# A change to a kernel

A Trainium2 kernel in raw Bass. Each change is traced through the code before it is run; then its result is given, and at the end why.

## The inputs

From the reference program:

~~~python
D_MODEL = 2048
BATCH = 1
SEQ = 256
DEPTH = 1
DEC_BATCH = 8
DEC_SEQ = 8
PAST_LEN = 2048
PAGE_SIZE = 128
N_HEADS = 16
N_KV = 4
HPG = N_HEADS // N_KV
HEAD_DIM = 64
ROPE_DIM = HEAD_DIM // 4
ROPE_THETA = 500000.0
BLOCK = 64
N_SEL = 16
WINDOW = 512
Q_BLOCK = 16
RW_HEADS = 16
RW_HEAD = 64
RW_DIM = RW_HEADS * RW_HEAD
LORA_W = 64
LORA_A = 64
LN_X_EPS = 64e-5
D_FF = 5632
CONV_W = 3
NORM_EPS = 1e-6
ATT_DIM = N_HEADS * HEAD_DIM
KV_COLS = 2 * N_KV * HEAD_DIM
SHIFT_COLS = 3 * RW_DIM + LORA_W + LORA_A
PROJ_SIZES = (ATT_DIM, KV_COLS, KV_COLS, KV_COLS, 3 * N_HEADS, SHIFT_COLS, 2 * D_MODEL)
RWKV_SIZES = (RW_DIM, RW_DIM, RW_DIM, LORA_W, LORA_A)
PROJ_COLS = ATT_DIM + 3 * KV_COLS + 3 * N_HEADS + SHIFT_COLS + 2 * D_MODEL
NEG = -1e30
kernel_name = 'nsa_rwkv7_convffn_hybrid_step'
~~~

The reference program's inputs, by name, type and shape:

~~~text
x_prompt: float32 [1, 256, 2048]
x_sample: float32 [8, 8, 2048]
cache_kv_cmp: float32 [1, 160, 128, 2, 4, 64]
cache_kv_sel: float32 [1, 160, 128, 2, 4, 64]
page_table: int32 [8, 16]
cache_kv_win: float32 [1, 8, 512, 2, 4, 64]
state_wkv: float32 [1, 8, 16, 64, 64]
state_shift: float32 [1, 8, 3200]
state_conv: float32 [1, 8, 2, 11264]
norm1_g: float32 [1, 2048]
w_in: float32 [1, 2048, 9904]
q_gain: float32 [1, 64]
k_gains: float32 [1, 3, 64]
w_cmp: float32 [1, 2, 64, 64]
mu_shift: float32 [1, 3200]
w0: float32 [1, 1024]
w_lora_w: float32 [1, 64, 1024]
a0: float32 [1, 1024]
w_lora_a: float32 [1, 64, 1024]
k_k: float32 [1, 1024]
k_a: float32 [1, 1024]
r_k: float32 [1, 1024]
ln_x_w: float32 [1, 1024]
ln_x_b: float32 [1, 1024]
w_branch_a: float32 [1, 1024, 2048]
w_branch_b: float32 [1, 1024, 2048]
w_out: float32 [1, 2048, 2048]
norm2_g: float32 [1, 2048]
w_up: float32 [1, 2048, 11264]
conv_w: float32 [1, 3, 11264]
conv_b: float32 [1, 11264]
w_down: float32 [1, 5632, 2048]
~~~

## The kernel

This version passes the check below. Parts that the changes do not touch are left out, as marked.

~~~python
from contextlib import ExitStack
import numpy as np
import concourse.bass as bass
from concourse import mybir
F32 = mybir.dt.float32
F32R = mybir.dt.float32r
I32 = mybir.dt.int32
ALU = mybir.AluOpType
ACT = mybir.ActivationFunctionType
AX = mybir.AxisListType
ds = bass.ds
DM = 2048
T = 256
DB = 8
TS = 8
# ... lines 16 to 19 left out
HPG = NH // NKV
# ... lines 21 to 23 left out
BLOCK = 64
NSEL = 16
WIN = 512
# ... lines 27 to 29 left out
DFF = 5632
EPS = 1e-6
NEG = -1e30
P = 128
NS = DB * TS
NT = T + NS
# ... lines 36 to 39 left out
C_SHIFT = C_GATE + 3 * NH
C_MERGE = C_SHIFT + SHIFT
KD = DM // P
NPG = PAST // PAGE
NBLK = PAST // BLOCK
TOK = [(0, 128), (128, 128), (256, 64)]
NP_BLK = T // BLOCK
CH = 16
WORK = 18680
RING = KD * NT + 3 * 4096
# ... lines 50 to 89 left out
    for size, top in ((CH, 128), (TS, 64)):
# ... lines 91 to 113 left out
        self.sem, self.names, self.cursor = sem, list(names), 0
    def done(self, name, ins):
        assert self.names[self.cursor] == name, (self.names[self.cursor], name)
        self.cursor += 1
        ins.then_inc(self.sem, 1)
    def turn(self):
        assert self.cursor == len(self.names), self.names[self.cursor:]
        self.cursor = 0
    def start(self, eng):
        eng.sem_inc(self.sem, 1)
    def at(self, name, turn=0):
# ... lines 125 to 129 left out
        self.eng, self.sem, self.n, self.base, self.before = eng, sem, 0, 0, None
# ... lines 131 to 140 left out
        self.base, self.n, self.before = 0, self.before + self.per * turns, None
class Parts:
    SLOTS, KG, COLS = 4, 4, 256
    def __init__(self, nc, scope, sems, name, granules):
        def sb(part, dt):
            return scope.enter_context(nc.sbuf_tensor(f"{name}_{part}", [P, self.SLOTS, self.KG, self.COLS], dt))
        self.nc = nc
        self.raw, self.hi, self.lo = sb("raw", F32), sb("hi", F32R), sb("lo", F32R)
        self.landed, self.rounded, self.split, self.used = sems["landed"], sems["rounded"], sems["split"], sems["used"]
        self.first = sems["count"]
        sems["count"] += granules
    def start_split(self, dve):
        if self.first == 0:
            dve.sem_inc(self.split, self.SLOTS)
    def start_use(self, pe):
        if self.first == 0:
            pe.sem_inc(self.used, self.SLOTS)
    def load(self, sp, at, j, src, n=256, before_dma=None):
        sp.wait_ge(self.split, at + (self.first + j + 1))
        if before_dma is not None:
            before_dma(sp)
        sp.dma_start(self.raw[:, j % 4, :, 0:n], src).then_inc(self.landed[j % 4], 16)
    def round(self, act, at, j, n=256):
        act.wait_ge(self.landed[j % 4], at * 4 + 16 * ((self.first + j) // 4 + 1))
        act.wait_ge(self.used, at + (self.first + j + 1))
        self.nc.scalar.copy(self.hi[:, j % 4, :, 0:n], self.raw[:, j % 4, :, 0:n]).then_inc(self.rounded, 1)
    def cut(self, dve, at, j, n=256):
        dve.wait_ge(self.rounded, at + (self.first + j + 1))
        self.nc.vector.tensor_tensor(self.lo[:, j % 4, :, 0:n], self.raw[:, j % 4, :, 0:n],
                                     self.hi[:, j % 4, :, 0:n].bitcast(F32), ALU.subtract).then_inc(self.split, 1)
    def ready(self, pe, at, j):
        pe.wait_ge(self.split, at + (self.first + j + 1 + self.SLOTS))
    def done(self, eng, at, j):
        eng.wait_ge(self.used, at + (self.first + j + 1 + self.SLOTS))
def build_layer(nc, a, o):
    top = ExitStack()
    with top:
        _layer(nc, a, o, top)
def _layer(nc, a, o, top):
    def sb(name, shape, dt=F32):
        return top.enter_context(nc.sbuf_tensor(name, shape, dt))
    def sem(name):
        return top.enter_context(nc.semaphore(name))
    def settled(eng):
        eng.sem_inc(passed, 1)
    const_in = sem("const_in")
    passed = sem("passed")
    cst = sb("cst", [P, NCONST])
    vecs = sb("vecs", [P, NVEC])
    conv = sb("conv", [P, 4, 88])
    gains = sb("gains", [P, 4, HD])
# ... lines 192 to 198 stand in the diff
    def ring_of(scope, name):
        return scope.enter_context(nc.sbuf_tensor(name, [P, RING], F32))[:, :]
    bank = [top.enter_context(nc.psum_tensor(f"bank{i}", [P, 512], F32)) for i in range(8)]
    def const(name, *shape):
        at, n = CONST[name]
        v = cst[:, at:at + n]
        if len(shape) == 2:
            v = v.rearrange("p (a b) -> p a b", b=shape[1])
        if len(shape) == 3:
            v = v.rearrange("p (a b c) -> p a b c", b=shape[1], c=shape[2])
        return v
    def vec(name, t):
        return vecs[:, VEC[name][0] + t:VEC[name][0] + t + 1]
    class Carve:
# ... lines 213 to 226 left out
    ident = const("ident")
    win_stores = sem("win_stores")
    def three_passes(out, wh, wl, xh, xl, weights_first, first, last):
        for n, (wp, xp) in enumerate(((wh, xh), (wh, xl), (wl, xh)) if weights_first else ((wh, xh), (wl, xh), (wh, xl))):
            lhs, rhs = (wp, xp) if weights_first else (xp, wp)
            ins = nc.tensor.matmul(out, lhs, rhs, start=first and n == 0, stop=last and n == 2)
        return ins
    def tile_pair(pe, parts, at, j, banks, nL, cols=(0, 1)):
# ... lines 235 to 240 left out
        last.then_inc(parts.used, 1)
    def norm_full(dve, k, full, gain, rstd, normed, lowered):
        if k >= 2:
            dve.wait_ge(lowered, k - 1)
        nc.vector.scalar_tensor_tensor(out=full[:, k % 2, :], in0=xT[:, k, :], scalar=vec(gain, k), in1=rstd,
                                       op0=ALU.mult, op1=ALU.mult).then_inc(normed, 1)
    def norm_low(dve, k, full, nL, halved, lowered):
        dve.wait_ge(halved, k + 1)
        nc.vector.tensor_tensor(nL[:, k, :], full[:, k % 2, :], nH[:, k, :].bitcast(F32), ALU.subtract).then_inc(lowered, 1)
    def norm_parts(dve, full, nL, gain, rstd, normed, halved, lowered):
        for k in range(KD):
            norm_full(dve, k, full, gain, rstd, normed, lowered)
            if k:
                norm_low(dve, k - 1, full, nL, halved, lowered)
        norm_low(dve, KD - 1, full, nL, halved, lowered)
    def norm_high(act, full, normed, halved):
        for k in range(KD):
            act.wait_ge(normed, k + 1)
            nc.scalar.copy(nH[:, k, :], full[:, k % 2, :]).then_inc(halved, 1)
    parts_sems = dict(landed=[sem(f"parts_landed{s}") for s in range(Parts.SLOTS)], rounded=sem("parts_rounded"),
                      split=sem("parts_split"), used=sem("parts_used"), count=0)
    products = ExitStack()
    nL = low_part(products, "n_lo_qkv")
    def load_and_norm():
# ... lines 265 to 268 left out
        sq = w(2, NT)
        rms = w(NT)
        rstd = w(NT)
        grow = w(4 * HD)
        full = w(2, NT)
        vec_in, x_in = sem("vec_in"), sem("x_in")
        vec_t, vec_got, x_t, x_got = sem("vec_t"), sem("vec_got"), sem("x_t"), sem("x_got")
        squared, summed, rooted, inverted, normed, halved, lowered = (
# ... lines 277 to 279 left out
            def _(sp):
                sp.dma_start(cst[:, :], a["shape_constants"]).then_inc(const_in, 16)
                for t, (t0, n) in enumerate(TOK):
                    src = a["x_prompt"][0, t0:t0 + n, :] if t < 2 else a["x_sample"].rearrange("b t d -> (b t) d")
                    sp.dma_start(xin[0:n, t, :], src).then_inc(x_in, 16)
# ... lines 285 to 342 left out
    def project_qkv():
# ... lines 344 to 347 left out
        parts = Parts(nc, products, parts_sems, "qkv", 44)
        made, taken, cleared, low_out = sem("qkv_made"), sem("qkv_taken"), sem("qkv_cleared"), sem("qkv_low_out")
        norm_sq, rooted, ready, stored = sem("qkv_sq"), sem("qkv_root"), sem("qkv_ready"), sem("qkv_stored")
        wv = a["w_in"].rearrange("l (k p) c -> p (l k) c", p=P)
# ... lines 352 to 355 left out
        with nc.Block() as block:
            @block.sync
            def _(sp):
                def store_rows(j):
# ... lines 360 to 362 left out
                    for t, (t0, n) in enumerate(TOK):
                        src = pkv[0:n, t, ATT + j * KVC:ATT + (j + 1) * KVC]
                        if t < 2:
                            dst = o["kv_%s_prompt" % name][0, 0, t0:t0 + n].rearrange("t c g d -> t (c g d)")
                            sp.dma_start(dst, src).then_inc(stored, 16)
                        elif name != "win":
                            dst = o["kv_%s_sample" % name].rearrange("l b t c g d -> (l b t) (c g d)")
                            sp.dma_start(dst, src).then_inc(stored, 16)
                        else:
                            for b in range(DB):
                                dst = o["kv_win_sample"][0, b, WIN - TS:WIN].rearrange("t c g d -> t (c g d)")
# ... lines 374 to 422 left out
            def _(pool):
                nc.gpsimd.memset(pkv[64:P, 2, :], 0.0).then_inc(cleared, 1)
                pool.dma_start(low_dram, nL[:, :, :]).then_inc(low_out, 16)
                pool.wait_ge(low_out, 16)
# ... lines 427 to 470 left out
    def prompt_setup():
# ... lines 472 to 477 left out
        zeroed, q_t, q_got, multiplied, sum_made, sum_got, kct, kcgot = (
            sem(f"ps_{n}") for n in ("zeroed", "q_t", "q_got", "mult", "sum_made", "sum_got", "kct", "kcgot"))
        with nc.Block() as block:
# ... lines 481 to 537 left out
            def _(pool):
                for t, (t0, n) in enumerate(TOK):
                    for gp in range(2):
                        src = pkv[0:n, t, gp * 512:gp * 512 + 512].rearrange("p (e h d) -> p h e d", e=2, d=HD)
                        dst = qp[0:n, t, gp * 512:gp * 512 + 512].rearrange("p (h e d) -> p h e d", e=2, d=HD)
                        nc.gpsimd.tensor_copy(dst, src).then_inc(permuted, 1)
                nc.gpsimd.memset(qrows[:, :, :, :], 0.0).then_inc(zeroed, 1)
            @block.vector
            def _(dve):
                dve.wait_ge(kc_in, 32)
                for t in range(2):
                    shape = [P, 2, NKV, HD]
                    nc.vector.tensor_tensor(prod[:, t, :].rearrange("p (c g d) -> p c g d", c=2, d=HD),
                                            pkv[:, t, ATT:ATT + KVC].rearrange("p (c g d) -> p c g d", c=2, d=HD),
                                            wcmp.unsqueeze(2).to_broadcast(shape), ALU.mult).then_inc(multiplied, 1)
# ... lines 553 to 556 left out
    def prompt_attention():
# ... lines 558 to 564 left out
        S = v(2, 2, T)
# ... lines 566 to 580 left out
        turned, copied = sem("pa_turned"), sem("pa_copied")
# ... lines 582 to 584 left out
        with nc.Block() as block:
# ... lines 586 to 672 left out
            def _(dve):
# ... lines 674 to 677 left out
                with dve.Fori(0, HPG) as h:
# ... lines 679 to 687 left out
                    for e in range(2):
                        ps = bank[2 + e][:, 0:32].rearrange("p (a e b c) -> p a e b c", a=2, e=2, b=2)[:, :, e]
                        dst = sc.rearrange("p (a e b) c -> p a e b c", e=2, b=2)[:, :, e]
# ... lines 691 to 707 left out
                    def out(u):
# ... lines 709 to 717 left out
                        dst = orow[:, qi, :].rearrange("p (g h d) -> p g h d", h=HPG, d=HD)[:, 2 * gp + e, ds(h, 1), :].rearrange("p a d -> p (a d)")
# ... lines 719 to 728 left out
    def sample_attention():
# ... lines 730 to 738 left out
        S = v2(PAST + TS)
# ... lines 740 to 746 left out
        slot = dict(s0=pages[0], s1=pages[1], s2=pages[2], s3=pages[3], w=pages[4], c0=pages[5], c1=more[0], c2=more[1], c3=more[2])
        landed = {n: sem(f"sa_landed_{n}") for n in slot}
# ... lines 749 to 759 left out
        with nc.Block() as block:
            @block.sync
            def _(sp):
                cmp_, sel_ = (a[n][0].rearrange("n t c g d -> n t (c g d)") for n in ("cache_kv_cmp", "cache_kv_sel"))
                def load(name, cache, b):
                    for j in range(4):
                        page = sp.value_load(table[0:1, ds(b * NPG + (4 * int(name[1]) + j), 1)].bitcast(I32), min_val=0, max_val=cache.shape[0] - 1)
                        sp.dma_start(slot[name][:, j:j + 1, :], cache[ds(page, 1), :, :].rearrange("n t c -> t n c")).then_inc(landed[name], 16)
# ... lines 768 to 1020 left out
    nL = low_part(products, "n_lo_shift")
# ... lines 1022 to 1033 left out
        ub = v(4, 1 + T + DB * (TS + 1))
        parts = Parts(nc, products, parts_sems, "shift", 52)
        taken, low_in = sem("sh_taken"), sem("sh_low_in")
        prev_in, prev_t, prev_got = sem("sh_prev_in"), sem("sh_prev_t"), sem("sh_prev_got")
        mixed, kept, zeroed = sem("sh_mixed"), sem("sh_kept"), sem("sh_zeroed")
        last_t, last_got, last_out = sem("sh_last_t"), sem("sh_last_got"), sem("sh_last_out")
        wv = a["w_in"].rearrange("l (k p) c -> p (l k) c", p=P)[:, :, C_SHIFT:C_MERGE]
# ... lines 1041 to 1090 left out
                def take_chunk(i, c):
                    parts.done(act, i * 16, 4 * c + 3)
                    for g in (2 * c, 2 * c + 1):
                        act.wait_ge(mixed, i * 8 + (g + 1))
                        act.wait_ge(kept, i * 8 + (g + 1))
                        take(g % 4, g % 4, prevT[:, ds(i * 8 + g, 1), :].rearrange("p a b -> p b a"))
                def turn(i, first):
                    for c in range(4):
                        for g in range(4 * c, 4 * c + 4):
                            parts.round(act, i * 16, g)
                        if c:
                            take_chunk(i, c - 1)
                        elif not first:
                            take_chunk(i - 1, 3)
# ... lines 1105 to 1152 left out
                def turn(i, first):
                    for c in range(4):
                        for g in range(4 * c, 4 * c + 4):
                            parts.cut(dve, i * 16, g)
                        if c:
                            mix_chunk(i, c - 1)
                        elif not first:
                            mix_chunk(i - 1, 3)
# ... lines 1161 to 1176 left out
        lora_in, tanhed, made, taken = sem("lr_in"), sem("lr_tanh"), sem("lr_made"), sem("lr_taken")
        with nc.Block() as block:
            @block.sync
            def _(sp):
                sp.dma_start(lora[0:64, :], a["w_lora_w"][0]).then_inc(lora_in, 16)
                sp.dma_start(lora[64:128, :], a["w_lora_a"][0]).then_inc(lora_in, 16)
# ... lines 1183 to 1194 left out
            def _(act):
                nc.scalar.activation(th[0:64, :], z[0:64, 24, :], ACT.Tanh).then_inc(tanhed, 1)
                for g in range(16):
                    t, e = g // 2, g % 2
                    act.wait_ge(made, g + 1)
                    nc.scalar.activation((rate if e else decay_in)[:, t, :], bank[g % 4][:, 0:NT], ACT.Sigmoid,
                                         bias=vec("a0" if e else "w0", t)).then_inc(taken, 1)
    low_rank()
    def recurrence():
        PAD = 3 * P
        v = Carve(ringflat)
        lw, lg, kk0, kk, k2, bb, bon, tmp = (v(NT) for _ in range(8))
        before, to_end = v(NT), v(NT)
# ... lines 1208 to 1219 left out
        S = v2(17, HD)
# ... lines 1221 to 1252 left out
        zeroed = sem("rw_zeroed")
# ... lines 1254 to 1260 left out
        with nc.Block() as block:
            @block.sync
            def _(sp):
                sp.sem_inc(state_out, 1)
                def load(p):
                    sp.wait_ge(PE2.sem, PE2.before(p))
                    for e in range(2):
                        src = a["state_wkv"][0, :, ds(p * 2 + e, 1), :, :].rearrange("b h v k -> v (b h) k")
                        sp.dma_start(srows[0:64, :, e * HD:(e + 1) * HD], src).then_inc(state_in, 16)
                def store(p):
                    sp.wait_ge(AC.sem, AC.at("out_p", p))
                    for e in range(2):
                        dst = o["wkv_prompt"][0, 0, ds(p * 2 + e, 1), :, :].rearrange("h v k -> v h k")
                        sp.dma_start(dst, orows[0:64, 0:1, e * HD:(e + 1) * HD]).then_inc(state_out, 16)
                        dst = o["wkv_sample"][0, :, ds(p * 2 + e, 1), :, :].rearrange("b h v k -> v (b h) k")
# ... lines 1276 to 1283 left out
            def _(pe):
# ... lines 1285 to 1294 left out
                def rows(p, n):
                    q, j = n // 3, n % 3
                    if n == 0:
                        pe.wait_ge(DV2.sem, DV2.at("ready", p))
# ... lines 1299 to 1464 left out
            def _(act):
# ... lines 1466 to 1479 left out
                def rows(p):
# ... lines 1481 to 1732 left out
    nL = low_part(products, "n_lo_merge")
    w = Carve(work, 8 * NT)
    mT = w(KD, NT)
    def merge():
# ... lines 1737 to 1739 left out
        parts = Parts(nc, products, parts_sems, "merge", 64)
        landed = [sem(f"mg_landed{i}") for i in range(2)]
        low_in, multiplied, gated, merged = sem("mg_low_in"), sem("mg_multiplied"), sem("mg_gated"), sem("mg_merged")
        wi = a["w_in"].rearrange("l (k p) c -> p (l k) c", p=P)[:, :, C_MERGE:]
        branch = [a[n].rearrange("l (k p) c -> p (l k) c", p=P) for n in ("w_branch_a", "w_branch_b")]
        with nc.Block() as block:
# ... lines 1746 to 1756 left out
            def _(pool):
                pool.dma_start(nL[:, :, :], low_dram).then_inc(low_in, 16)
            @block.tensor
            def _(pe):
# ... lines 1761 to 1763 left out
                with pe.Fori(0, 8) as i:
                    for s, src in enumerate((oT, yT)):
# ... lines 1766 to 1768 left out
                        pe.wait_ge(landed[s], i * 16 + 16)
                        for h in range(2):
# ... lines 1771 to 1773 left out
                            last.then_inc(multiplied, 1)
            @block.scalar
            def _(act):
# ... lines 1777 to 1781 left out
                def turn(i, first):
# ... lines 1783 to 1786 left out
                    for g in range(4, 8):
                        parts.round(act, i * 8, g)
                    gate(i, 0)
                act.sem_inc(gated, 4)
                turn(0, True)
                with act.Fori(1, 8) as i:
# ... lines 1793 to 1795 left out
            def _(dve):
                dve.sem_inc(merged, 2)
                parts.start_split(dve)
                own = Chain(dve, sem("mg_dve"))
                def merge_turn(i):
                    own.body(i, 4)
                    for h in range(2):
                        for s in range(2):
                            dve.wait_ge(gated, i * 4 + (2 * s + h + 1 + 4))
                            dve.wait_ge(multiplied, i * 4 + (2 * s + h + 1 + 4))
                            own(nc.vector.tensor_tensor(pr[:, 2 * s + h, :], sg[:, 2 * s + h, :], bank[4 + 2 * s + h][:, 0:NT], ALU.mult))
                        nc.vector.tensor_tensor(mT[:, ds(i * 2 + h, 1), :].rearrange("p a t -> p (a t)"), pr[:, h, :], pr[:, 2 + h, :], ALU.add).then_inc(merged, 1)
                    dve.wait_ge(merged, i * 2 + 4)
                def turn(i, first):
                    for g in range(4):
                        parts.cut(dve, i * 8, g)
                    if not first:
                        merge_turn(i - 1)
                    for g in range(4, 8):
                        parts.cut(dve, i * 8, g)
                turn(0, True)
                with dve.Fori(1, 8) as i:
                    turn(i, False)
# ... lines 1819 to 1839 stand in the diff
                        k = c % 2 * 8
                        sp.dma_start(slots[:, c], wv[:, k:k + 8, ds(i * 512 + c // 2 * 256, 256)]).then_inc(landed[c], 16)
# ... lines 1842 to 1847 stand in the diff
                        for h in range(2):
                            g = c // 2 * 2 + h
                            if c % 2 == 0:
                                pe.wait_ge(added, i * 4 + (g + 1))
                            for k in range(8):
                                last = nc.tensor.matmul(bank[g][:, 0:NT], slots[:, c, k, h * P:(h + 1) * P], mT[:, c % 2 * 8 + k, :],
                                                        start=c % 2 == 0 and k == 0, stop=c % 2 == 1 and k == 7)
                        last.then_inc(used, 1)
                pe.wait_ge(added, KD + 4)
                for k in range(KD):
                    pe.wait_ge(squared, k + 1)
                    nc.tensor.matmul(bank[0][:, 0:NT], const("ones"), sq[:, k % 2, :], start=k == 0, stop=k == KD - 1).then_inc(summed, 1)
            @block.vector
            def _(dve):
                dve.sem_inc(added, 4)
                with dve.Fori(0, 4) as i:
                    for g in range(4):
                        dve.wait_ge(used, i * 4 + (2 * (g // 2) + 2 + 4))
                        x = xT[:, ds(i * 4 + g, 1), :].rearrange("p a t -> p (a t)")
                        nc.vector.tensor_tensor(x, x, bank[g][:, 0:NT], ALU.add).then_inc(added, 1)
                dve.wait_ge(added, KD + 4)
                for k in range(KD):
                    if k >= 2:
# ... lines 1871 to 1904 stand in the diff
            return x[:, lo:lo + T], s[:, :, lo:lo + TS]
# ... lines 1906 to 1926 stand in the diff
                    for s in range(2):
                        for q in range(4):
                            last = nc.tensor.transpose(bank[6 + s][0:2 + 2 * DB, q * P:(q + 1) * P], tails[:, 4 * s + q, :], ident)
                    last.then_inc(turned, 1)
                def turn(i, first):
# ... lines 1932 to 1956 stand in the diff
                    for s in range(2):
                        nc.scalar.copy(trow[0:2 + 2 * DB, s, :], bank[6 + s][0:2 + 2 * DB, :]).then_inc(copied, 1)
                    act.wait_ge(copied, i * 2 + (2 + 1))
                    for s in range(2):
                        cols = ds(i * 512 + s * DFF, 512)
                        act.dma_start(o["conv_prompt"][0, 0, :, cols], trow[0:2, s, :]).then_inc(stored, 16)
                        act.dma_start(o["conv_sample"].rearrange("l b w c -> (l b w) c")[:, cols], trow[2:2 + 2 * DB, s, :]).then_inc(stored, 16)
                def turn(i, first):
                    for c in range(4):
# ... lines 1966 to 1977 stand in the diff
                        act.wait_ge(mixed, i * 8 + (g + 1))
                        act.wait_ge(kept, i * 8 + (g + 1))
                        s = ub[:, u, 2 + T:].rearrange("p (b t) -> p b t", t=TS + 2)
                        pr = prev[:, ds(i * 4 + (f + v * NF), 1), :].rearrange("p a (b j) -> p (a b) j", j=2)
                        nc.scalar.copy(s[:, :, 0:2], pr)
                        nc.scalar.copy(s[:, :, 2:], bank[u][:, T:NT].rearrange("p (b t) -> p b t", t=TS))
                        nc.scalar.copy(ub[:, u, 2:2 + T], bank[u][:, 0:T]).then_inc(taken, 1)
                    if c % 2 == 1:
# ... lines 1986 to 2002 stand in the diff
                        pool.wait_ge(turned, i + 1)
                        settled(pool)
                        u = g % 4
                        s = ub[:, u, 2 + T:].rearrange("p (b t) -> p b t", t=TS + 2)
                        dst = tails[:, 4 * v + f, :]
                        nc.gpsimd.tensor_copy(dst[:, 0:2], ub[:, u, T:T + 2])
# ... lines 2009 to 2028 stand in the diff
                        own(nc.vector.tensor_scalar(cp, p0, tap(0), tap(3), ALU.mult, ALU.add))
                        stt(out=cs, in0=s1, scalar=tap(1), in1=cs, op0=ALU.mult, op1=ALU.add)
                        own(stt(out=cp, in0=p1, scalar=tap(1), in1=cp, op0=ALU.mult, op1=ALU.add))
                        stt(out=cs, in0=s2, scalar=tap(2), in1=cs, op0=ALU.mult, op1=ALU.add)
                        stt(out=cp, in0=p2, scalar=tap(2), in1=cp, op0=ALU.mult, op1=ALU.add).then_inc(mixed, 1)
                    if c % 2 == 1:
                        dve.wait_ge(mixed, i * 8 + (2 * c + 2 + 4))
# ... lines 2036 to 2135 stand in the diff
          "w_up", "conv_w", "conv_b", "w_down"]
OUTPUTS = [("y_prompt", (1, T, DM)), ("y_sample", (DB, TS, DM)),
           ("kv_cmp_prompt", (1, 1, T, 2, NKV, HD)), ("kv_cmp_sample", (1, DB, TS, 2, NKV, HD)),
           ("kv_sel_prompt", (1, 1, T, 2, NKV, HD)), ("kv_sel_sample", (1, DB, TS, 2, NKV, HD)),
           ("kv_win_prompt", (1, 1, T, 2, NKV, HD)), ("kv_win_sample", (1, DB, WIN, 2, NKV, HD)),
           ("wkv_prompt", (1, 1, NH, HD, HD)), ("wkv_sample", (1, DB, NH, HD, HD)),
           ("shift_prompt", (1, 1, SHIFT)), ("shift_sample", (1, DB, SHIFT)),
           ("conv_prompt", (1, 1, 2, 2 * DFF)), ("conv_sample", (1, DB, 2, 2 * DFF))]
def kernel(**inputs):
    import concourse.bacc as bacc
    from concourse.bass_utils import run_bass_kernel_spmd
# ... lines 2147 to 2154 left out
~~~

## The check

Each version is built for the chip and then run in the instruction-level simulator with its race detector on. The run must end, and the outputs must be finite and agree with the reference within bounds. A version can fail by a data race, a semaphore race, a deadlock, NaN or inf, wrong values, a read of memory that it has not written, or a refusal by the build. The simulator fills memory that was never written with NaN and refuses most reads of bytes that still belong to an earlier tile.

## Change 1, to the kernel above

~~~diff
--- before.py
+++ after.py
@@ -192,7 +192,8 @@
     xT = sb("xT", [P, KD, NT])
     oT = sb("oT", [P, 8, NT])
     nH = sb("n_hi", [P, KD, NT], F32R)
-    work = sb("work", [P, WORK])
+    mixer = ExitStack()
+    work = mixer.enter_context(nc.sbuf_tensor("work", [P, WORK], F32))
     low_dram = nc.dram_tensor("n_lo_kept", (P, KD, NT), F32R, kind="Internal").ap()
     def low_part(scope, name):
         return scope.enter_context(nc.sbuf_tensor(name, [P, KD, NT], F32R))
@@ -1819,21 +1820,28 @@
                 merge_turn(7)
     merge()
     products.close()
-    ffn = ExitStack()
-    nL = low_part(ffn, "n_lo_ffn")
     output = ExitStack()
+    oflat = oT[:, :, :].rearrange("p a b -> p (a b)")
+    NF = DFF // P
+    prev = oflat[:, 0:2 * NF * 2 * DB].rearrange("p (a b) -> p a b", b=2 * DB)
+    rstd2 = oflat[:, 2 * NF * 2 * DB:2 * NF * 2 * DB + NT]
     def project_out():
         landed = [sem(f"wo_landed{i}") for i in range(4)]
         used, added = sem("wo_used"), sem("wo_added")
         squared, summed, rooted, inverted = sem("wo_squared"), sem("wo_summed"), sem("wo_rooted"), sem("wo_inverted")
-        normed, halved, lowered = sem("n2_normed"), sem("n2_halved"), sem("n2_lowered")
+        rows_in, rows_t, rows_got = sem("up_rows_in"), sem("up_rows_t"), sem("up_rows_got")
+        later = output.enter_context(nc.sbuf_tensor("rows_later", [P, 24 * P], F32))
+        rows = [work[0:2 * DB, 7680:11776], work[0:2 * DB, 11776:15872], later[0:2 * DB, :]]
+        GROUPS = (32, 32, 24)
         v = Carve(work, 0)
-        sq, rms, rstd, full = v(2, NT), v(NT), v(NT), v(2, NT)
+        sq, rms = v(2, NT), v(NT)
         wv = a["w_out"].rearrange("l (k p) c -> p (l k) c", p=P)
         slots = output.enter_context(nc.sbuf_tensor("ring_out", [P, 4, 8, 256], F32))
         with nc.Block() as block:
             @block.sync
             def _(sp):
+                for g, n in enumerate(GROUPS):
+                    sp.dma_start(rows[g], a["state_conv"].rearrange("l b w c -> (l b w) c")[:, 4096 * g:4096 * g + n * P]).then_inc(rows_in, 16)
                 with sp.Fori(0, 4) as i:
                     for c in range(4):
                         sp.wait_ge(used, i * 4 + (c + 1))
@@ -1842,6 +1850,11 @@
             @block.tensor
             def _(pe):
                 pe.sem_inc(used, 4)
+                pe.wait_ge(rows_in, 48)
+                for g, n in enumerate(GROUPS):
+                    for t in range(n):
+                        last = nc.tensor.transpose(bank[4 + g][:, 16 * t:16 * t + 16], rows[g][:, t * P:(t + 1) * P], ident[0:2 * DB, 0:2 * DB])
+                last.then_inc(rows_t, 1)
                 with pe.Fori(0, 4) as i:
                     for c in range(4):
                         pe.wait_ge(landed[c], i * 16 + 16)
@@ -1871,34 +1884,39 @@
                         dve.wait_ge(summed, k - 1)
                     nc.vector.tensor_tensor(sq[:, k % 2, :], xT[:, k, :], xT[:, k, :], ALU.mult).then_inc(squared, 1)
                 dve.wait_ge(rooted, 1)
-                nc.vector.reciprocal(rstd, rms).then_inc(inverted, 1)
-                dve.wait_ge(inverted, 1)
-                norm_parts(dve, full, nL, "norm2_g", rstd, normed, halved, lowered)
+                nc.vector.reciprocal(rstd2, rms).then_inc(inverted, 1)
             @block.scalar
             def _(act):
+                act.wait_ge(rows_t, 1)
+                for g, n in enumerate(GROUPS):
+                    nc.scalar.copy(prev[:, 32 * g:32 * g + n, :], bank[4 + g][:, 0:16 * n].rearrange("p (a b) -> p a b", b=16)).then_inc(rows_got, 1)
                 act.wait_ge(summed, KD)
                 nc.scalar.activation(rms, bank[0][:, 0:NT], ACT.Sqrt, bias=const("eps")[:, 0:1], scale=1.0 / DM).then_inc(rooted, 1)
-                norm_high(act, full, normed, halved)
     project_out()
     output.close()
-    w = Carve(work)
-    NF = DFF // P
-    gT = w(NF, NT)
-    def up_and_conv():
-        rows = work[0:2 * DB, 0:2 * DFF]
-        prev = w(2 * NF, 2 * DB)
-        UB = 2 + T + DB * (TS + 2)
-        ub = w(4, UB)
-        cb = w(4, NT)
-        ov = Carve(oT[:, :, :].rearrange("p a b -> p (a b)"))
-        tails = ov(8, 2 + 2 * DB)
-        trow = ov(2, 512)
-        parts = Parts(nc, ffn, parts_sems, "up", 16 * (NF // 4))
-        rows_in, rows_t, rows_got, zeroed = sem("up_rows_in"), sem("up_rows_t"), sem("up_rows_got"), sem("up_zeroed")
-        taken, tapped, mixed, active, done = sem("up_taken"), sem("up_tapped"), sem("up_mixed"), sem("up_active"), sem("up_done")
-        kept, turned, copied, stored = sem("up_kept"), sem("up_turned"), sem("up_copied"), sem("up_stored")
+    mixer.close()
+    nL = sb("n_lo_ffn", [P, KD, NT], F32R)
+    parts = Parts(nc, top, parts_sems, "ffn", 0)
+    PART = (24, 20)
+    gH = sb("g_hi", [P, PART[0], NT], F32R)
+    gL = sb("g_lo", [P, PART[0], NT], F32R)
+    ffn_work = sb("ffn_work", [P, 2800])
+    w = Carve(ffn_work)
+    UB = 2 + T + DB * (TS + 2)
+    ub = w(4, UB)
+    cb = w(4, NT)
+    tails = w(8, 2 + 2 * DB)
+    trow = oflat[:, 1408:1408 + 1024].rearrange("p (a b) -> p a b", b=512)
+    zeroed, normed, halved, lowered = sem("up_zeroed"), sem("n2_normed"), sem("n2_halved"), sem("n2_lowered")
+    taken, mixed, active = sem("up_taken"), sem("up_mixed"), sem("up_active")
+    multiplied, high, low = sem("up_multiplied"), sem("up_high"), sem("up_low")
+    kept, turned, copied, stored = sem("up_kept"), sem("up_turned"), sem("up_copied"), sem("up_stored")
+    up_own = sem("up_dve_own")
+    def up_and_conv(i0, i1):
+        begin = i0 == 0
         wv = a["w_up"].rearrange("l (k p) c -> p (l k) c", p=P)
-        NTURN = NF // 4
+        parts.first = parts_sems["count"] - 16 * i0
+        parts_sems["count"] += 16 * (i1 - i0)
         def seg(x, lo, n, width):
             base = 2 if width > TS else 0
             s = x[:, base + T:].rearrange("p (b t) -> p b t", t=width)
@@ -1906,21 +1924,14 @@
         with nc.Block() as block:
             @block.sync
             def _(sp):
-                sp.dma_start(rows, a["state_conv"].rearrange("l b w c -> (l b w) c")).then_inc(rows_in, 16)
-                with sp.Fori(0, NTURN) as i:
+                with sp.Fori(i0, i1) as i:
                     for g in range(16):
                         c, k = g // 4, g % 4 * 4
                         parts.load(sp, i * 16, g, wv[:, k:k + 4, ds(i * 512 + ((c // 2) * 256 + (c % 2) * DFF), 256)])
             @block.tensor
             def _(pe):
-                parts.start_use(pe)
-                pe.sem_inc(turned, 1)
-                pe.wait_ge(rows_in, 16)
-                for g in range(3):
-                    for t in range(32 * g, min(32 * g + 32, 2 * NF)):
-                        last = nc.tensor.transpose(bank[g][:, 16 * (t - 32 * g):16 * (t - 32 * g) + 16], rows[:, t * P:(t + 1) * P], ident[0:2 * DB, 0:2 * DB])
-                last.then_inc(rows_t, 1)
-                pe.wait_ge(rows_got, 3)
+                if begin:
+                    pe.sem_inc(turned, 1)
                 def tails_to_rows(i):
                     pe.wait_ge(kept, i * 8 + (8 + 4))
                     pe.wait_ge(copied, i * 2 + 1)
@@ -1932,25 +1943,27 @@
                     for c in range(4):
                         pe.wait_ge(taken, i * 8 + (2 * c + 2))
                         for g in range(4 * c, 4 * c + 4):
+                            if begin and first and c == 0:
+                                pe.wait_ge(lowered, 4 * g + 4)
                             tile_pair(pe, parts, i * 16, g, bank[2 * (c % 2):2 * (c % 2) + 2], nL)
                         if c == 1 and not first:
                             tails_to_rows(i - 1)
-                turn(0, True)
-                with pe.Fori(1, NTURN) as i:
+                turn(i0, True)
+                with pe.Fori(i0 + 1, i1) as i:
                     turn(i, False)
-                tails_to_rows(NTURN - 1)
+                tails_to_rows(i1 - 1)
             @block.scalar
             def _(act):
-                act.sem_inc(stored, 1)
-                act.sem_inc(taken, 4)
-                act.sem_inc(copied, 1)
-                own = Chain(act, sem("up_act_own"))
-                act.wait_ge(rows_t, 1)
-                for g in range(3):
-                    n = min(32, 2 * NF - 32 * g)
-                    nc.scalar.copy(prev[:, 32 * g:32 * g + n, :], bank[g][:, 0:16 * n].rearrange("p (a b) -> p a b", b=16)).then_inc(rows_got, 1)
-                act.wait_ge(rows_got, 3)
-                act.wait_ge(zeroed, 1)
+                if begin:
+                    act.sem_inc(stored, 1)
+                    act.sem_inc(taken, 4)
+                    act.sem_inc(copied, 1)
+                    norm_high(act, cb, normed, halved)
+                    act.wait_ge(zeroed, 1)
+                def high_part(i, f):
+                    for h in range(2):
+                        act.wait_ge(multiplied, i * 4 + (f + h + 1))
+                        nc.scalar.copy(gH[:, ds(i * 4 + (f + h - 4 * i0), 1), :], cb[:, h:h + 1, :]).then_inc(high, 1)
                 def rows_out(i):
                     act.wait_ge(turned, i + 2)
                     act.wait_ge(stored, i * 64 + 1)
@@ -1966,12 +1979,16 @@
                         for g in range(4 * c, 4 * c + 4):
                             parts.round(act, i * 16, g)
                         if c:
-                            take_chunk(i, c - 1)
+                            take_chunk(i, c - 1, first)
                         elif not first:
-                            take_chunk(i - 1, 3)
+                            take_chunk(i - 1, 3, first)
                         if c == 2 and not first:
                             rows_out(i - 1)
-                def take_chunk(i, c):
+                def take_chunk(i, c, first):
+                    if c == 2:
+                        high_part(i, 0)
+                    elif c == 0 and not first:
+                        high_part(i - 1, 2)
                     parts.done(act, i * 16, 4 * c + 3)
                     for g in (2 * c, 2 * c + 1):
                         f, v, u = c // 2 * 2 + g % 2, c % 2, g % 4
@@ -1986,17 +2003,19 @@
                         act.wait_ge(mixed, i * 8 + (2 * c + 4))
                         for h in range(2):
                             nc.scalar.activation(cb[:, h, :], cb[:, h, :], ACT.Silu).then_inc(active, 1)
-                turn(0, True)
-                with act.Fori(1, NTURN) as i:
+                turn(i0, True)
+                with act.Fori(i0 + 1, i1) as i:
                     turn(i, False)
-                take_chunk(NTURN - 1, 3)
-                rows_out(NTURN - 1)
-                act.wait_ge(stored, 64 * NTURN + 1)
+                take_chunk(i1 - 1, 3, False)
+                rows_out(i1 - 1)
+                high_part(i1 - 1, 2)
+                act.wait_ge(stored, 64 * i1 + 1)
             @block.gpsimd
             def _(pool):
-                pool.sem_inc(kept, 4)
-                nc.gpsimd.memset(ub[:, :, 0:2], 0.0).then_inc(zeroed, 1)
-                with pool.Fori(0, NTURN) as i:
+                if begin:
+                    pool.sem_inc(kept, 4)
+                    nc.gpsimd.memset(ub[:, :, 0:2], 0.0).then_inc(zeroed, 1)
+                with pool.Fori(i0, i1) as i:
                     for g in range(8):
                         f, v = g // 4 * 2 + g % 2, g // 2 % 2
                         pool.wait_ge(taken, i * 8 + (g + 1 + 4))
@@ -2009,20 +2028,31 @@
                         nc.gpsimd.tensor_copy(dst[:, 2:].rearrange("p (b j) -> p b j", j=2), s[:, :, TS:TS + 2]).then_inc(kept, 1)
             @block.vector
             def _(dve):
-                dve.sem_inc(mixed, 4)
-                dve.sem_inc(done, 2)
-                own = Chain(dve, sem("up_dve_own"))
+                own = Chain(dve, up_own)
                 stt = nc.vector.scalar_tensor_tensor
-                dve.wait_ge(zeroed, 1)
-                parts.start_split(dve)
-                def convolve(i, c):
+                if begin:
+                    dve.sem_inc(mixed, 4)
+                    dve.sem_inc(low, 2)
+                    norm_parts(dve, cb, nL, "norm2_g", rstd2, normed, halved, lowered)
+                    dve.wait_ge(lowered, KD)
+                    dve.wait_ge(zeroed, 1)
+                def low_part_of(i, f):
+                    for h in range(2):
+                        dve.wait_ge(high, i * 4 + (f + h + 1))
+                        t = ds(i * 4 + (f + h - 4 * i0), 1)
+                        nc.vector.tensor_tensor(gL[:, t, :], cb[:, h:h + 1, :], gH[:, t, :].bitcast(F32), ALU.subtract).then_inc(low, 1)
+                def convolve(i, c, first):
+                    if c == 2:
+                        low_part_of(i, 0)
+                    elif c == 0 and not first:
+                        low_part_of(i - 1, 2)
                     own.body(i * 4 + c, 4)
                     for g in (2 * c, 2 * c + 1):
                         f, v, u = c // 2 * 2 + g % 2, c % 2, g % 4
                         dve.wait_ge(taken, i * 8 + (g + 1 + 4))
                         def tap(j):
                             return conv[:, j, ds(i * 4 + (f + v * NF), 1)]
-                        dve.wait_ge(done, i * 4 + (f + 1))
+                        dve.wait_ge(low, i * 4 + (c // 2 * 2 + 2))
                         cp, cs = cb[:, u, 0:T], cb[:, u, T:NT].rearrange("p (b t) -> p b t", t=TS)
                         (p0, s0), (p1, s1), (p2, s2) = (seg(ub[:, u], j, T, TS + 2) for j in range(3))
                         nc.vector.tensor_scalar(cs, s0, tap(0), tap(3), ALU.mult, ALU.add)
@@ -2036,100 +2066,133 @@
                         for h in range(2):
                             f = c // 2 * 2 + h
                             dve.wait_ge(active, i * 4 + (f + 1))
-                            nc.vector.tensor_tensor(gT[:, ds(i * 4 + f, 1), :].rearrange("p a t -> p (a t)"), cb[:, h, :], cb[:, 2 + h, :], ALU.mult).then_inc(done, 1)
+                            nc.vector.tensor_tensor(cb[:, h, :], cb[:, h, :], cb[:, 2 + h, :], ALU.mult).then_inc(multiplied, 1)
                 def turn(i, first):
                     for c in range(4):
                         for g in range(4 * c, 4 * c + 4):
                             parts.cut(dve, i * 16, g)
                         if c:
-                            convolve(i, c - 1)
+                            convolve(i, c - 1, first)
                         elif not first:
-                            convolve(i - 1, 3)
-                turn(0, True)
-                with dve.Fori(1, NTURN) as i:
+                            convolve(i - 1, 3, first)
+                turn(i0, True)
+                with dve.Fori(i0 + 1, i1) as i:
                     turn(i, False)
-                convolve(NTURN - 1, 3)
-    up_and_conv()
-    ffn.close()
-    def down():
-        landed = [sem(f"dn_landed{i}") for i in range(4)]
-        used, made, added, turned, copied, stored = (sem(f"dn_{n}") for n in ("used", "made", "added", "turned", "copied", "stored"))
-        v = Carve(work, NF * NT)
-        yrow = v(2, 3, 256)
+                convolve(i1 - 1, 3, False)
+                low_part_of(i1 - 1, 2)
+    def down(part, per_turn, turns):
+        final = part == 1
+        KG = PART[part] // 4
+        K0 = PART[0] * part
+        added = sem(f"dn_added{part}")
+        if final:
+            rows_t, rows_got, y_out = sem("dn_rows_t"), sem("dn_rows_got"), sem("dn_y_out")
+        yo = oT[:, 0:4, :]
+        yrow = Carve(ffn_work)(2, 3, 256)
         wv = a["w_down"].rearrange("l (k p) c -> p (l k) c", p=P)
-        KQ = NF // 4
-        slots = top.enter_context(nc.sbuf_tensor("ring_down", [P, 4, KQ, 256], F32))
-        slot = [slots[:, c] for c in range(4)]
+        parts.first = parts_sems["count"]
+        parts_sems["count"] += KG * 8
+        N = KG * per_turn
         with nc.Block() as block:
             @block.sync
             def _(sp):
-                with sp.Fori(0, 4) as i:
-                    for u in range(2):
-                        for c in range(4):
-                            sp.wait_ge(used, i * 8 + (4 * u + c + 1))
-                            sp.dma_start(slot[c], wv[:, KQ * c:KQ * (c + 1), ds(i * 512 + u * 256, 256)]).then_inc(landed[c], 16)
+                with sp.Fori(0, turns) as i:
+                    for g in range(N):
+                        k = K0 + g % KG * 4
+                        parts.load(sp, i * N, g, wv[:, k:k + 4, ds(i * (per_turn * 256) + g // KG * 256, 256)])
+            @block.tensor
+            def _(pe):
+                if final:
+                    pe.sem_inc(rows_t, 4)
+                def to_rows(i, c):
+                    for h in range(2):
+                        pe.wait_ge(added, i * (2 * per_turn) + (2 * c + h + 1 + 4))
+                        pe.wait_ge(rows_got, i * (4 * per_turn) + (4 * c + 2 * h + 2))
+                        for t, (t0, n) in enumerate(TOK):
+                            last = nc.tensor.transpose(bank[4 + 2 * (c % 2) + h][0:n, t * P:(t + 1) * P], yo[:, 2 * (c % 2) + h, t0:t0 + n], ident)
+                        last.then_inc(rows_t, 1)
+                def turn(i, first):
+                    for c in range(per_turn):
+                        pe.wait_ge(added, i * (2 * per_turn) + (2 * c + 2))
+                        for q in range(KG):
+                            g = c * KG + q
+                            parts.ready(pe, i * N, g)
+                            for h in range(2):
+                                for kk in range(4):
+                                    k = 4 * q + kk
+                                    cols = slice(h * P, (h + 1) * P)
+                                    last = three_passes(bank[2 * (c % 2) + h][:, 0:NT], parts.hi[:, g % 4, kk, cols], parts.lo[:, g % 4, kk, cols],
+                                                        gH[:, k, :], gL[:, k, :], True, k == 0, k == 4 * KG - 1)
+                            last.then_inc(parts.used, 1)
+                        if final:
+                            if c:
+                                to_rows(i, c - 1)
+                            elif not first:
+                                to_rows(i - 1, per_turn - 1)
+                turn(0, True)
+                with pe.Fori(1, turns) as i:
+                    turn(i, False)
+                if final:
+                    to_rows(turns - 1, per_turn - 1)
             @block.scalar
             def _(act):
-                act.sem_inc(copied, 8)
-                act.sem_inc(stored, 48)
-                with act.Fori(0, 4) as i:
-                    for u in range(2):
-                        act.wait_ge(stored, i * 96 + (48 if u else 48))
-                        for h in range(2):
-                            act.wait_ge(turned, i * 4 + (2 * u + h + 1 + 4))
-                            b = bank[4 + 2 * u + h]
-                            nc.scalar.copy(yrow[:, u, 0:2, h * P:(h + 1) * P], b[:, 0:256].rearrange("p (a b) -> p a b", b=P)).then_inc(copied, 1)
-                            nc.scalar.copy(yrow[0:64, u, 2, h * P:(h + 1) * P], b[0:64, 256:384]).then_inc(copied, 1)
-                        act.wait_ge(copied, i * 8 + (4 * u + 4 + 8))
-                        cols = ds(i * 512 + u * 256, 256)
-                        for t, (t0, n) in enumerate(TOK):
-                            dst = o["y_prompt"][0, t0:t0 + n, cols] if t < 2 else o["y_sample"].rearrange("b t d -> (b t) d")[:, cols]
-                            act.dma_start(dst, yrow[0:n, u, t, :]).then_inc(stored, 16)
-                act.wait_ge(stored, 96 * 4 + 48)
-            @block.tensor
-            def _(pe):
-                pe.sem_inc(used, 4)
-                pe.sem_inc(turned, 4)
-                def to_rows(i, u):
+                def out(i, c):
+                    u = c % 2
+                    act.wait_ge(y_out, i * (48 * per_turn) + (48 * c + 48))
                     for h in range(2):
-                        pe.wait_ge(added, i * 4 + (2 * u + h + 1 + 4))
-                        pe.wait_ge(copied, i * 8 + (4 * u + 2 * h + 2))
-                        for t, (t0, n) in enumerate(TOK):
-                            last = nc.tensor.transpose(bank[4 + 2 * u + h][0:n, t * P:(t + 1) * P], yo[:, 2 * u + h, t0:t0 + n], ident)
-                        last.then_inc(turned, 1)
+                        act.wait_ge(rows_t, i * (2 * per_turn) + (2 * c + h + 1 + 4))
+                        b = bank[4 + 2 * u + h]
+                        nc.scalar.copy(yrow[:, u, 0:2, h * P:(h + 1) * P], b[:, 0:256].rearrange("p (a b) -> p a b", b=P)).then_inc(rows_got, 1)
+                        nc.scalar.copy(yrow[0:64, u, 2, h * P:(h + 1) * P], b[0:64, 256:384]).then_inc(rows_got, 1)
+                    act.wait_ge(rows_got, i * (4 * per_turn) + (4 * c + 4 + 8))
+                    cols = ds(i * (256 * per_turn) + c * 256, 256)
+                    for t, (t0, n) in enumerate(TOK):
+                        dst = o["y_prompt"][0, t0:t0 + n, cols] if t < 2 else o["y_sample"].rearrange("b t d -> (b t) d")[:, cols]
+                        act.dma_start(dst, yrow[0:n, u, t, :]).then_inc(y_out, 16)
                 def turn(i, first):
-                    for u in range(2):
-                        pe.wait_ge(added, i * 4 + (2 * u + 2))
-                        for c in range(4):
-                            if c == 1:
-                                if u == 1:
-                                    to_rows(i, 0)
-                                elif not first:
-                                    to_rows(i - 1, 1)
-                            pe.wait_ge(landed[c], i * 32 + 16 * (u + 1))
-                            for h in range(2):
-                                for k in range(KQ):
-                                    last = nc.tensor.matmul(bank[2 * u + h][:, 0:NT], slot[c][:, k, h * P:(h + 1) * P], gT[:, KQ * c + k, :],
-                                                            start=c == 0 and k == 0, stop=c == 3 and k == KQ - 1)
-                                last.then_inc(made, 1)
-                            pe.wait_ge(made, i * 16 + (8 * u + 2 * c + 2))
-                            pe.sem_inc(used, 1)
+                    for c in range(per_turn):
+                        for g in range(c * KG, (c + 1) * KG):
+                            parts.round(act, i * N, g)
+                        if final and (c >= 2 or not first):
+                            out(i if c >= 2 else i - 1, c - 2 if c >= 2 else per_turn + c - 2)
+                if final:
+                    act.sem_inc(rows_got, 8)
+                    act.sem_inc(y_out, 96)
                 turn(0, True)
-                with pe.Fori(1, 4) as i:
+                with act.Fori(1, turns) as i:
                     turn(i, False)
-                to_rows(3, 1)
+                if final:
+                    out(turns - 1, per_turn - 2)
+                    out(turns - 1, per_turn - 1)
+                    act.wait_ge(y_out, 48 * 8 + 96)
             @block.vector
             def _(dve):
                 dve.sem_inc(added, 4)
-                with dve.Fori(0, 4) as i:
-                    for u in range(2):
-                        for h in range(2):
-                            dve.wait_ge(made, i * 16 + (8 * u + 7 + h))
-                            x = xT[:, ds(i * 4 + 2 * u + h, 1), :].rearrange("p a t -> p (a t)")
-                            dve.wait_ge(turned, i * 4 + (2 * u + h + 1))
-                            nc.vector.tensor_tensor(yo[:, 2 * u + h, :], x, bank[2 * u + h][:, 0:NT], ALU.add).then_inc(added, 1)
-    yo = oT[:, 0:4, :]
-    down()
+                def add(i, c):
+                    parts.done(dve, i * N, (c + 1) * KG - 1)
+                    for h in range(2):
+                        x = xT[:, ds(i * (2 * per_turn) + (2 * c + h), 1), :].rearrange("p a t -> p (a t)")
+                        dst = x
+                        if final:
+                            dst = yo[:, 2 * (c % 2) + h, :]
+                            dve.wait_ge(rows_t, i * (2 * per_turn) + (2 * c + h + 1))
+                        nc.vector.tensor_tensor(dst, x, bank[2 * (c % 2) + h][:, 0:NT], ALU.add).then_inc(added, 1)
+                def turn(i, first):
+                    for c in range(per_turn):
+                        for g in range(c * KG, (c + 1) * KG):
+                            parts.cut(dve, i * N, g)
+                        if c:
+                            add(i, c - 1)
+                        elif not first:
+                            add(i - 1, per_turn - 1)
+                turn(0, True)
+                with dve.Fori(1, turns) as i:
+                    turn(i, False)
+                add(turns - 1, per_turn - 1)
+    up_and_conv(0, PART[0] // 4)
+    down(0, 2, 4)
+    up_and_conv(PART[0] // 4, NF // 4)
+    down(1, 4, 2)
 INPUTS = ["x_prompt", "x_sample", "cache_kv_cmp", "cache_kv_sel", "page_table", "cache_kv_win", "state_wkv",
           "state_shift", "state_conv", "norm1_g", "w_in", "q_gain", "k_gains", "w_cmp", "mu_shift", "w0", "w_lora_w",
           "a0", "w_lora_a", "k_k", "k_a", "r_k", "ln_x_w", "ln_x_b", "w_branch_a", "w_branch_b", "w_out", "norm2_g",
~~~

### Trace

1. The hunks, in order.
   - `work` moves to a closable stack `mixer`; same size, WORK floats.
   - `project_out` gains the `state_conv` rows (`rows`, `later`, `rows_in/t/got`, banks 4-6) and writes `prev` and `rstd2` into `oT`. Normalisation leaves it.
   - After `mixer.close()`: `nL`, one `Parts` "ffn", `gH`, `gL` [P,24,NT], `ffn_work` (`ub`, `cb`, `tails`), `trow` in `oT`, shared semaphores.
   - `up_and_conv(i0, i1)` runs twice (0-6 and 6-11). It normalises at the start of the first call, and writes the product in `cb`, then `gH`/`gL` through `multiplied`, `high`, `low`.
   - `down(part, per_turn, turns)` runs as (0,2,4) and (1,4,2). It takes three passes from `parts`, adds into `xT`, then into `yo`, with `rows_t`, `rows_got`, `y_out`.

2. Space, per partition. Before, at the widest: `xT` 20480 + `oT` 10240 + `nH` 20480 + `work` 74720 + ring 69632 = 195552 bytes, plus constants. After `mixer.close()`: 20480 + 10240 + 20480 + `nL` 20480 + parts 49152 + `gH` 30720 + `gL` 30720 + `ffn_work` 11200 = 193472, plus the same constants. In `project_out`, ring_out 32768 + `later` 12288 = 45056, below 69632. Both stay below the old widest. Semaphores in these functions fall from 38 to 33.

3. Overlays in `project_out`. `mT` covers work 2560..7680; `rows` covers 7680..11776 and 11776..15872; `sq` and `rms` end at 960. They are disjoint. The columns are 4096+4096+3072 = 11264 = 2*DFF. `rows_in` waits for 48, the full total of three DMAs. The transposes fill banks 4, 5, 6 up to 512 columns, while matmuls use banks 0-3, so the copies from 4-6 meet no PE write. `prev` is 88*16 = 1408 floats and `rstd2` is 1408..1728, inside 2560. Nothing in this block reads `oT`.

4. Does `trow` (1408..2432) destroy `rstd2` while it is read? The first `rows_out` waits `turned`, which follows PE work on tiles that waited `lowered`. ScalarE itself has waited `normed` to 16 in `norm_high`. The read is over. `yo` (0..1280) overlaps `prev`, but only the final `down` writes it, after the second `up_and_conv`; `down(0)` uses `dst = x`. `ffn_work`: 1352 + 1280 + 144 = 2776 of 2800. Closed.

5. Normalisation in `cb`. DVE's `norm_low` waits `halved`, and then `dve.wait_ge(lowered, KD)` precedes any convolution. PE waits `lowered` for 4, 8, 12, 16 at g = 0..3, matching the k tiles of each granule. `zeroed` is awaited by ScalarE and DVE. Closed.

6. `Parts` counts. Earlier granules total 44+52+64 = 160, so the dropped start credits were already no-ops (`if self.first == 0`). Call one has first = 160 and ends at 256; `down(0)` adds 6*8 = 48, giving 304. Call two has first = 304-96 = 208. At i = 6, j = 0 the landed wait is 384 + 16*(52+1) = 1232 = 16*77, the 77th use of slot 0. `down` turns hold 12 and 20 granules, both multiples of 4, so slots stay aligned.

7. The `cb` protocol. `low` starts at 2; chunk c waits i*4 + (c//2*2 + 2). At i = 0, c = 2 that is 4, met by `low_part_of(0, 0)`. At i = 6, c = 0 it is 26 = 2+24, met by the tail `low_part_of(i1 - 1, 2)`. `high_part(i-1, 2)` runs in `take_chunk(i, 0)`, after ScalarE has done the Silu that DVE's `convolve(i-1, 3)` needs, so no cycle forms. `gH` indices run 0..23 and 0..19.

8. Persistent counts across the calls. At i = 6: `turned` 7 = 6+1; `stored` 385 = 6*64+1; `taken` 4+48 = 52 ≥ 50; `copied` 13 = 6*2+1. `up_own` uses absolute bodies `i * 4 + c`, four chained operations each, 96 after 24. The body of `Chain.body` is left out; the printed argument is consistent.

9. `down` on PE and DVE. Chunk n waits `added` ≥ 2n+2 with 4 initial, so chunk n-2 has been read from the bank pair. `add` waits all granules of its chunk through `parts.done`. `yo` reuse waits `rows_t` ≥ 2n+h+1 with 4 initial, hence `to_rows(n-2)`. Bank 4-7 reuse waits `rows_got` ≥ 4n+2h+2 with 8 initial, hence `out(n-2)`. Banks 0-3 and 4-7 do not mix. No cycle appears: `out(n-2)` needs `to_rows(n-2)`, which PE issues before chunk n.

10. Is `yrow` free when `out` overwrites it? The guard is `act.wait_ge(y_out, i * (48 * per_turn) + (48 * c + 48))`, with `act.sem_inc(y_out, 96)` first and three DMAs of 16 per chunk.
   - Chunk 0 waits 48, chunk 1 waits 96: both met by the credit.
   - Chunk 2 waits 144. By then ScalarE has issued the stores of chunk 0 (+48) and chunk 1 (+48), possible total 192. The wait needs any 48 of those 96.
   - Chunk 3 waits 192 with 240 possible; chunk 7, in turn i = 1, waits 192+192 = 384 with 96+7*48 = 432 possible.

   So chunk 1's stores from `yrow[:, 1]` can supply increments while a chunk 0 store still reads `yrow[:, 0]`.

11. Could issue on one queue order those increments? The Trainium skill's page on DMA says completion is not FIFO per issuing engine, and that two DMAs in flight sharing a semaphore can let a wait pass early. The `t = 2` store has 64 partitions and the others 128, all on that one semaphore. Nothing else awaits chunk 0's stores before chunk 2 writes `yrow[:, 0]`.

12. Did the old code carry the same ambiguity? It started `stored` at 48 and waited `i * 96 + (48 if u else 48)`. At u = 0 that equals everything issued so far, a full drain; at u = 1 the same value was already reached. No wait there had two candidate sets of increments. The new depth of two chunks on one semaphore introduces it. The final wait of 48*8+96 = 480 is the full total and is sound.

13. Weighing. Space, overlays, granule counts and the `low`/`high` handshake close. The fault is `y_out`: from chunk 2 on, different DMA increments can satisfy the wait, whatever the schedule happens to be. The consequence is a write to `yrow` that is not ordered after its earlier store, but the ambiguous wait is reached before that write. The forecast is a semaphore race in the final `down`.

Verdict before the run: it fails with a semaphore race (chance of passing: 8 in 100).

### Result

The version failed with a semaphore race.

~~~text
SemaphoreRace: Activation (I-17782) waits for semaphore $239 dn_y_out >= 144, which can be met by Activation (I-17732) (incremented it to 112), Activation (I-17733) (incremented it to 128), Activation (I-17734) (incremented it to 144) and also by Activation (I-17758) (incremented it to 160), Activation (I-17759) (incremented it to 176), Activation (I-17760) (incremented it to 192): on hardware the wait may pass after either.
~~~

## Trying a fix

Steps 10 and 11 found this: `dn_y_out >= 144` is chunk 2's wait, the credit is 96, I-17732 to I-17734 are chunk 0's stores and I-17758 to I-17760 are chunk 1's. Each half of `yrow` needs its own semaphore, which keeps the two-chunk depth.

~~~diff
--- before.py
+++ after.py
@@ -2087,5 +2087,6 @@
         added = sem(f"dn_added{part}")
         if final:
-            rows_t, rows_got, y_out = sem("dn_rows_t"), sem("dn_rows_got"), sem("dn_y_out")
+            rows_t, rows_got = sem("dn_rows_t"), sem("dn_rows_got")
+            y_out = [sem(f"dn_y_out{u}") for u in range(2)]
         yo = oT[:, 0:4, :]
         yrow = Carve(ffn_work)(2, 3, 256)
@@ -2139,5 +2140,5 @@
                 def out(i, c):
                     u = c % 2
-                    act.wait_ge(y_out, i * (48 * per_turn) + (48 * c + 48))
+                    act.wait_ge(y_out[u], i * (24 * per_turn) + (48 * (c // 2) + 48))
                     for h in range(2):
                         act.wait_ge(rows_t, i * (2 * per_turn) + (2 * c + h + 1 + 4))
@@ -2149,5 +2150,5 @@
                     for t, (t0, n) in enumerate(TOK):
                         dst = o["y_prompt"][0, t0:t0 + n, cols] if t < 2 else o["y_sample"].rearrange("b t d -> (b t) d")[:, cols]
-                        act.dma_start(dst, yrow[0:n, u, t, :]).then_inc(y_out, 16)
+                        act.dma_start(dst, yrow[0:n, u, t, :]).then_inc(y_out[u], 16)
                 def turn(i, first):
                     for c in range(per_turn):
@@ -2158,5 +2159,6 @@
                 if final:
                     act.sem_inc(rows_got, 8)
-                    act.sem_inc(y_out, 96)
+                    for u in range(2):
+                        act.sem_inc(y_out[u], 48)
                 turn(0, True)
                 with act.Fori(1, turns) as i:
@@ -2165,5 +2167,6 @@
                     out(turns - 1, per_turn - 2)
                     out(turns - 1, per_turn - 1)
-                    act.wait_ge(y_out, 48 * 8 + 96)
+                    for u in range(2):
+                        act.wait_ge(y_out[u], 48 * 4 + 48)
             @block.vector
             def _(dve):
~~~

With a credit of 48 on each semaphore, chunk 2 waits for 96, which is the credit plus all three stores of chunk 0. In turn 1, chunk 0 waits for 144 and chunk 2 for 192, each again everything issued on that half. Both final waits are 240, the full total. Later stores are issued after the wait. One more semaphore is needed, 34 against the old 38. The remaining risk is a second fault in the final `down` or wrong values behind this one. Chance of passing: 88 in 100.

The patched version passed the check.

The run confirms the forecast: with one semaphore per half of `yrow`, every `y_out` wait in `out` and both final waits are full totals, and the patched version passes, though it was not run on a chip. The patch cures the fault. The credit of 48 on each half keeps the two-chunk depth, so no overlap of the change is given up; it costs one more semaphore. The code shows no other place to mend.

## Why change 1 failed

The deciding rule is that DMA completion is not FIFO per issuing engine, so increments of a later DMA can meet a wait meant for an earlier one on the same semaphore. The Trainium skill's DMA page states this. Among DMA increments on one semaphore, one that the wait does not count is safe only when it is ordered after the wait or after the increments that the wait counted. Chunk 1's stores had neither order against chunk 2's wait. Before the change, the u = 0 wait `i * 96 + 48` drained every store. By that page a chip could overwrite `yrow[:, 0]` while chunk 0 is still being stored; not run.

The trace in hindsight. The forecast was right. Steps 10 and 11 decided it: one gave the arithmetic, the other the rule that makes it a fault. Step 12 correctly explains why the older counts were sound. Step 8 rested on the left-out body of `Chain.body`. The patched version differs only in the `y_out` semaphores, their credits and their waits, and passes, so the space, granule-count, `cb` and bank doubts of steps 2 to 9 are settled for the build and the simulator, not for a chip.

To carry over. When several DMAs share one semaphore, compare the value of each wait with the starting credit plus all increments that can have been issued by then. Any increment beyond the value must be ordered after the wait or after the increments that it counts; otherwise it can stand in for an awaited one. Raising the starting credit to deepen the buffering is one way to create such a case. One semaphore per buffer keeps the depth and makes each wait a full total.
